# Vector program-order windows around operand preparation and the Strassen products in the first trips of the FFN loop

A Trainium2 kernel in Tile, reviewed for correctness before it was run.

## The reference

~~~python
import math
import jax, jax.numpy as jnp
from jax import lax
import numpy as np
D_MODEL = 1024
BATCH = 1
SEQ = 1024
DEPTH = 1
CHUNK = 64
N_ATTN_HEADS = 8
HEAD_DIM = 64
ATTN_WIDTH = N_ATTN_HEADS * HEAD_DIM
CONV_GROUPS = 8
CONV_WIDTH_CH = 512
CONV_K = 3
Q_BLOCK = 128
FFN_HIDDEN = int(math.ceil(8 * D_MODEL / 3 / 256) * 256)
RMS_EPS = 1e-6
_COLS = [ATTN_WIDTH, ATTN_WIDTH, ATTN_WIDTH, N_ATTN_HEADS,
         CONV_WIDTH_CH, CONV_WIDTH_CH, CONV_WIDTH_CH,
         D_MODEL, D_MODEL]
IN_COLS = sum(_COLS)
_SPLITS = list(np.cumsum(_COLS)[:-1])
kernel_name = "hybrid_shortconv_fox_sandwich_block"
def rmsnorm(x, g):
    xf = x.astype(jnp.float32)
    y = xf * lax.rsqrt(jnp.mean(xf * xf, axis=-1, keepdims=True) + RMS_EPS)
    return (y * g.astype(jnp.float32)).astype(x.dtype)
def causal_depthwise_conv(z, w):
    c = z.shape[-1]
    return lax.conv_general_dilated(
        z, w[:, None, :].astype(z.dtype), window_strides=(1,),
        padding=[(CONV_K - 1, 0)], dimension_numbers=("NWC", "WIO", "NWC"),
        feature_group_count=c)
def forgetting_attention(q, k, v, logf):
    s_len = q.shape[1]
    scale = 1.0 / math.sqrt(q.shape[-1])
    c = jnp.cumsum(logf, axis=1).transpose(0, 2, 1)
    outs = []
    for s0 in range(0, s_len, Q_BLOCK):
        s1 = s0 + Q_BLOCK
        logits = jnp.einsum("bqhd,bkhd->bhqk", q[:, s0:s1], k[:, :s1],
                            preferred_element_type=jnp.float32) * scale
        logits = logits + c[:, :, s0:s1, None] - c[:, :, None, :s1]
        qpos = jnp.arange(s0, s1)[:, None]
        kpos = jnp.arange(s1)[None, :]
        logits = jnp.where(kpos <= qpos, logits, -jnp.inf)
        p = jax.nn.softmax(logits, axis=-1)
        outs.append(jnp.einsum("bhqk,bkhd->bqhd", p.astype(v.dtype), v[:, :s1]))
    return jnp.concatenate(outs, axis=1)
def mixer(h, w_in, b_f, conv_w, w_branch, w_out):
    bsz, s_len, _ = h.shape
    proj = jnp.einsum("bsd,dn->bsn", h, w_in)
    q, k, v, f_logit, g_b, g_c, hc, gate_conv, gate_attn = jnp.split(proj, _SPLITS, axis=-1)
    ya = g_b * causal_depthwise_conv(g_c * hc, conv_w)
    shp = (bsz, s_len, N_ATTN_HEADS, HEAD_DIM)
    logf = jax.nn.log_sigmoid(f_logit.astype(jnp.float32) + b_f.astype(jnp.float32))
    yb = forgetting_attention(q.reshape(shp), k.reshape(shp), v.reshape(shp), logf)
    yb = yb.reshape(bsz, s_len, ATTN_WIDTH)
    ya_d = jnp.einsum("bsc,cd->bsd", ya, w_branch[0])
    yb_d = jnp.einsum("bsc,cd->bsd", yb, w_branch[1])
    merged = jax.nn.sigmoid(gate_conv) * ya_d + jax.nn.sigmoid(gate_attn) * yb_d
    return jnp.einsum("bsd,de->bse", merged, w_out)
def swiglu(h, w_gate_up, w_down):
    gu = jnp.einsum("bsd,df->bsf", h, w_gate_up)
    g, u = jnp.split(gu, 2, axis=-1)
    return jnp.einsum("bsf,fd->bsd", jax.nn.silu(g) * u, w_down)
def setup_inputs(seed: int = 0) -> dict:
    key = jax.random.key(seed)
    ks = jax.random.split(key, 12)
    f32 = jnp.float32
    def nrm(k, shape, fan_in):
        return jax.random.normal(k, shape, f32) * (fan_in ** -0.5)
    def gain(k):
        return 1.0 + 0.05 * jax.random.normal(k, (DEPTH, D_MODEL), f32)
    return {
        "x": jax.random.normal(ks[0], (BATCH, SEQ, D_MODEL), f32),
        "norm_mix_pre": gain(ks[1]),
        "norm_mix_post": gain(ks[2]),
        "w_in": nrm(ks[3], (DEPTH, D_MODEL, IN_COLS), D_MODEL),
        "b_f": 2.0 + 0.5 * jax.random.normal(ks[4], (DEPTH, N_ATTN_HEADS), f32),
        "conv_w": nrm(ks[5], (DEPTH, CONV_K, CONV_WIDTH_CH), CONV_K),
        "w_branch": nrm(ks[6], (DEPTH, 2, ATTN_WIDTH, D_MODEL), ATTN_WIDTH),
        "w_out": nrm(ks[7], (DEPTH, D_MODEL, D_MODEL), D_MODEL),
        "norm_ffn_pre": gain(ks[8]),
        "norm_ffn_post": gain(ks[9]),
        "w_gate_up": nrm(ks[10], (DEPTH, D_MODEL, 2 * FFN_HIDDEN), D_MODEL),
        "w_down": nrm(ks[11], (DEPTH, FFN_HIDDEN, D_MODEL), FFN_HIDDEN),
    }
def reference(x, norm_mix_pre, norm_mix_post, w_in, b_f, conv_w, w_branch, w_out,
              norm_ffn_pre, norm_ffn_post, w_gate_up, w_down):
    for l in range(DEPTH):
        h = rmsnorm(x, norm_mix_pre[l])
        m = mixer(h, w_in[l], b_f[l], conv_w[l], w_branch[l], w_out[l])
        x = x + rmsnorm(m, norm_mix_post[l])
        h = rmsnorm(x, norm_ffn_pre[l])
        f = swiglu(h, w_gate_up[l], w_down[l])
        x = x + rmsnorm(f, norm_ffn_post[l])
    return x
_drawn_inputs = setup_inputs
def setup_inputs(seed=0):
    import zlib
    import numpy as np
    out = dict(_drawn_inputs(seed))
    spreads = {}
    factors = {}
    for name, (base, spread) in spreads.items():
        noise = np.random.default_rng([zlib.crc32(name.encode()), seed]).standard_normal(out[name].shape)
        drawn = base * np.exp(spread * noise) if base else spread * noise
        out[name] = __import__('jax').numpy.asarray(drawn.astype(out[name].dtype))
    for name, factor in factors.items():
        out[name] = (out[name] * factor).astype(out[name].dtype)
    return out
~~~

## The kernel before

This version deadlocked:

~~~text
DeadlockException: Deadlock detected!
Tile c21_7420 (needed by I-7421, InstDMACopy from kernel.py::63) is waiting for a slot of tag 'c21' (without tag= or offset=, a tile's tag is its name) of pool 'f' (bufs=2); all of that tag's slots are held by c21_7209, c21_7320.
Tile raw_7214 (needed by I-7215, InstDMACopy from kernel.py::63) is waiting for a slot of tag 'raw' (without tag= or offset=, a tile's tag is its name) of pool 'w' (bufs=3); all of that tag's slots are held by raw_7112, raw_7114, raw_7212.
Tile lo_7125 (needed by I-7127, InstTensorTensor from kernel.py::63) is waiting for a slot of tag 'lo' (without tag= or offset=, a tile's tag is its name) of pool 'w' (bufs=3); all of that tag's slots are held by lo_7099, lo_7103, lo_7121.
If the tiles on a line above must be live at the same time, raise bufs= for their tag or give some of them another tag.
  line 1822, in kernel: with _tile.TileContext(nc) as tc:
~~~

Parts that the change does not touch are left out, as marked.

~~~python
from collections import defaultdict, deque
from contextlib import ExitStack
from types import SimpleNamespace
import concourse.bass as bass
import concourse.tile as tile
from concourse import mybir
from concourse.masks import make_identity, make_upper_triangular
from concourse._compat import with_exitstack
F32 = mybir.dt.float32
F32R = mybir.dt.float32r
AF = mybir.ActivationFunctionType
ALU = mybir.AluOpType
PSUM = bass.MemoryType.PSUM
DRAM = bass.MemoryType.DRAM
P = 128
S = 1024
D = 1024
KT = D // P
ST = S // P
NC = 512
H = 8
HD = 64
AW = 512
FH = 2816
NF = FH // P
NK = NF // 2
NG = (NK + 1) // 2
EPS = 1e-6
BIG = 1e30
C_Q, C_K, C_V = 0, 512, 1024
C_GB, C_GC, C_HC = 1544, 2056, 2568
C_GATE_C, C_GATE_A = 3080, 4104
VF = AW + H
TAIL = 4
NPRE = 10
# ... lines 36 to 53 left out
):
    n1, n2 = slice(0, NC), slice(NC, S)
    engines = ("tensor", "vector", "scalar", "gpsimd", "sync")
    strict = [()]
    class InOrder:
        def __init__(self, name):
            self.name, self.engine = name, getattr(bass_nc, name)
        def __getattr__(self, name):
            def call(*args, **kw):
                ins = getattr(self.engine, name)(*args, **kw)
                if self.name in strict[0] and ins is not None:
                    tc.keep_in_program_order(ins)
                return ins
# ... lines 67 to 77 left out
    def pool(name, bufs=1, side="left", space=None):
# ... lines 79 to 87 left out
        return stack.enter_context(tc.tile_pool(**kw)), stack.close
# ... lines 89 to 110 left out
    c_dram = dpool.tile([H, S], F32, name="c_dram")
    v_dram = dpool.tile([S, AW], F32, name="v_dram")
    x2_dram = dpool.tile([S, D], F32, name="x2_dram")
    qk_dram = [dpool.tile([2, P, S], F32, name=f"qk_dram{j}") for j in range(4)]
    ya_dram = [dpool.tile([P, S], F32, name=f"ya_dram{m}") for m in range(4)]
    a_dram = {
        o: [dpool.tile([2, P, NC], F32, name=f"a_dram{o}{g}") for g in range(NG)]
        for o in ("A11", "A12", "A22", "S1", "S2", "S3", "S4")
    }
    pre_dram = [dpool.tile([2, P, NC], F32, name=f"pre_dram{f}") for f in range(NPRE)]
    ri_dram = [dpool.tile([2, S], F32, name=f"ri_dram{j}") for j in range(4)]
    wt_dram = [dpool.tile([2, 4, P, 2, NC], F32, name=f"wt_dram{n}") for n in range(2)]
    w22_dram = dpool.tile([2, 4, P, NC], F32, name="w22_dram")
    sg_dram = [dpool.tile([2, P, S], F32, name=f"sg_dram{d}") for d in range(8)]
    ident = cpool.tile([P, P], F32, name="ident")
    make_identity(bass_nc, ident)
    tri = cpool.tile([P, P], F32, name="tri")
    make_upper_triangular(bass_nc, tri)
    ones = cpool.tile([P, P], F32, name="ones")
    nc.vector.memset(ones, 1.0)
    mask = cpool.tile([P, P], F32, name="mask")
    cw = cpool.tile([P, 3, 4], F32, name="cw")
    bf = cpool.tile([P, H], F32, name="bf")
    ff = cpool.tile([P, ST, H], F32, name="ff")
    def pad(p, columns, name):
        p.tile([P, columns], F32, name=name, bufs=1)
    gcol = cpool.tile([P, KT], F32, name="gcol")
    pad(stat, 24, "pad_s")
    def bcast_row(row, p, **kw):
        g = p.tile([P, row.shape[-1]], F32, **kw)
        nc.sync.dma_start(g, row.partition_broadcast(P))
        return g
    def st_tile(name, w=1):
        return stat.tile([P, w], F32, tag=name, name=name)
# ... lines 145 to 165 left out
    def z_tile(name, dt=F32, w=S):
        return zp.tile([P, S], dt, tag="z", name=name, bufs=2)[:, :w]
    h_pool, h_close = pool("h1", side="right")
    def h_pair(name, shape):
        return [h_pool.tile(shape, F32R, name=f"{name}{t}") for t in "hl"]
# ... lines 171 to 179 left out
    def load_x(st):
        xt = ax.tile([P, D], F32, tag="x", name="xt", bufs=3)
# ... lines 182 to 186 left out
    def b12_tile():
        return ap.tile([P, NC + P], F32, tag="b12", name="b12", bufs=2)
    def load_wv():
        k = len(wrs)
        if k < 4:
            wr = ax.tile([P, VF], F32, tag="wr", name="wr", bufs=4)
# ... lines 193 to 195 left out
        wrs.append(wr)
    strict[0] = engines
    gm = ax.tile([P, D], F32, name="gm")
    g8 = gm[:KT, :P]
# ... lines 200 to 208 left out
    wvh = av.tile([P, KT, VF], F32R, name="wvh")
    wvl = av.tile([P, KT, VF], F32R, name="wvl")
    def vs_tile():
        return av.tile([P, VF], F32, tag="vs", name="vs", bufs=2)
    for _ in range(2):
        vs_tile()
    spin = psa.tile([P, 2, NC], F32, tag="pv", name="spin", bufs=2)
    zero = ap.tile([P, 4, P], F32R, tag="b12h", name="zero", bufs=2)
# ... lines 217 to 226 left out
    gps = psa.tile([P, 4, P], F32, tag="mm", name="gps")[:, 0, :KT]
# ... lines 228 to 235 left out
    def norm_sum(st):
        xt = xq.popleft()
        hn = ap.tile([P, D], F32, tag="hn", name="hn", bufs=2)
# ... lines 239 to 250 left out
    def turn(st, hn):
# ... lines 252 to 255 left out
        for q in range(2):
            tp = psa.tile([P, 4, P], F32, tag="mm", name="tp")
# ... lines 258 to 261 left out
        if st < 4:
            if hraw is None:
                hraw = av.tile([P, KT, NC], F32, name="hraw")
# ... lines 265 to 293 left out
        b12h = ap.tile([P, 4, P], F32R, tag="b12h", name="b12h", bufs=2)
        b12l = ap.tile([P, 4, P], F32R, tag="b12l", name="b12l", bufs=2)
# ... lines 296 to 311 left out
    def v_parts(ops, at):
        pv = psa.tile([P, 2, NC], F32, tag="pv", name="pv", bufs=2)
# ... lines 314 to 329 left out
    def v_tile(st, ops):
        pv = psa.tile([P, 2, NC], F32, tag="pv", name="pv", bufs=2)
# ... lines 332 to 354 left out
    hn = ap.tile([P, D], F32, tag="hn", name="hn", bufs=2)
# ... lines 356 to 381 left out
    for st in range(ST):
        ops, rest = cur
        if st == 0:
# ... lines 385 to 387 left out
            pv0 = v_parts(ops, {4: second})
            strict[0] = ("vector", "scalar", "gpsimd")
            sum2 = norm_sum(2)
            rest()
            hn = norm_rest(2, *sum2[:2], rms_scale(sum2[2]))
            v_out(0, pv0)
            nc.gpsimd.dma_start(bf, b_f[0].partition_broadcast(P))
            strict[0] = ()
            continue
        if st + 1 < ST:
# ... lines 398 to 400 left out
        if st + 3 == ST:
            ax_close()
            w0, w0_close = pool("w0", side="right")
            def w0_tile(tag, dt=F32R):
                return w0.tile([P, KT, P], dt, tag=tag, name=tag, bufs=1)
# ... lines 406 to 418 left out
    def wtile(tag, bufs, dt=F32, shape=(P, KT, P)):
        return wpool.tile(list(shape), dt, tag=tag, name=tag, bufs=bufs)
# ... lines 421 to 434 left out
    LO, UP = slice(0, 4), slice(4, 8)
# ... lines 436 to 501 left out
    def bank(psp, name):
        return psp.tile([P, NC], F32, tag="mm", name=name)
# ... lines 504 to 515 left out
    def t_(tmp, name):
        return tmp.tile([P, NC], F32, tag=name, name=name)
# ... lines 518 to 524 left out
    def strassen(w, hb, psp, tmp, p1=None, steps=None):
        def add_(*args):
            if steps is None:
                return add(*args)
            strict[0] = ("vector",)
            add(*args)
            strict[0] = ()
            next(steps)
        b1 = None
# ... lines 534 to 555 left out
    def wo_steps(k):
# ... lines 557 to 564 left out
        copy(h[:, 0], b[:, 1])
        strict[0] = ("vector",)
        sub(a[:, 0], a[:, 1], a[:, 0])
        sub(a[:, 1], b[:, 1], a[:, 1])
# ... lines 569 to 572 left out
        sub(b[:, 0], b[:, 0], b[:, 1])
        strict[0] = ()
        for n, t in enumerate(both):
            yield
            h = flat(w0_tile("h0")).rearrange("p (a b) -> p a b", a=2)
            copy(h, t)
            strict[0] = ("vector",)
            sub(t.bitcast(F32R), t, f32(h))
            strict[0] = ()
            nc.gpsimd.dma_start(wt_dram[n][0, k], f32(h))
            nc.gpsimd.dma_start(wt_dram[n][1, k], t)
# ... lines 584 to 594 left out
    cs_ = t0_.tile([P, H, ST], F32, name="cs_")
    for _ in range(2):
        t0_.tile([P, 2 * ST], F32, tag="rsum", name="rsum", bufs=2)
    rows4 = t0_.tile([P, 4, S], F32, tag="rows4", name="rows4", bufs=1)
# ... lines 599 to 647 left out
    def cb_of(j, e, again=False):
        key = j, e, again
        if key not in cbs:
            if j % 2 and not again:
                cbs[key] = t1.tile([P, S], F32, tag="cb", name="cb", bufs=2)
# ... lines 653 to 677 left out
    def load_v(j):
        if j:
            t = t1.tile([P, ST, P], F32, tag="v", name="v", bufs=2)
# ... lines 681 to 686 left out
    def qk(j, i):
# ... lines 688 to 690 left out
        sps = [pss.tile([P, 2, NC], F32, tag="S", name="sp", bufs=2) for _ in range(1 + wide)]
# ... lines 692 to 715 left out
    def p_tile(t, e):
        if (t, e) not in ps_:
            if t == 1:
                ps_[t, e] = flat(wtile("sx", 1) if e else raw_t())
            else:
                ps_[t, e] = (
                    t1.tile([P, S], F32, tag="p", name="pt", bufs=2) if t % 2 else rows4[:, 2 + e]
# ... lines 723 to 752 left out
    def turn_bank(t, e, half, engine):
# ... lines 754 to 757 left out
        if (t, e) not in ptTs:
            ptTs[t, e] = (
                t1.tile([P, ST, P], F32, tag="pT", name="ptT", bufs=4)
# ... lines 761 to 763 left out
        tps = pss.tile([P, 4, P], F32, tag="T", name="tps", bufs=2)
# ... lines 765 to 777 left out
    NU = len(steps)
    sps, nms, ps_, ptTs = {}, {}, {}, {}
    def step_qk(t):
        j, rows_ = steps[t]
        if j not in rsums:
            rsums[j] = t0_.tile([P, 2 * ST], F32, tag="rsum", name="rsum", bufs=2)
        for i in rows_:
            sps[t, i] = qk(j, i)
    def last_pair(w):
        mb, ma = (pst.tile([P, NC], F32, tag=t, name=t) for t in ("mb", "ma"))
# ... lines 788 to 836 left out
    for ij, (kind, j, _, _) in enumerate(jobs):
# ... lines 838 to 841 left out
        if ij < 2:
            if ij == 0:
                strict[0] = ("vector", "scalar", "sync")
                heads = [
                    prep_first(wcols(a), t) for (_, _, a, _), t in zip(jobs, ((r0, h0, l0), None))
# ... lines 847 to 865 left out
                nc.sync.dma_start(cw, conv_w[0].rearrange("t (c p) -> p t c", p=P))
                strict[0] = ()
            (w, r1), (c11, p1, _) = heads[ij], firsts[ij]
            w = {**w, **(prep_rest(wcols(jobs[ij][3]), r1) if ij else rest0)}
# ... lines 870 to 883 left out
        else:
            w = pairs.get()
            psm_close()
            strict[0] = engines
            pss, pss_close = pool("pss", space=PSUM)
            c11, c12, c21, c22 = last_pair(w)
        if kind == "qk":
            so = c11
            if ij > 1:
                so = pp.tile([P, NC], F32, tag="so", name="so")
# ... lines 894 to 901 left out
        elif kind == "gb":
            for m, parts in ((j, (c11, c12)), (j + 1, (c21, c22))):
                zt = zts.pop(m)
                for n in range(2):
                    o = n * NC
                    ot = pp.tile([P, NC], F32, tag="so", name="ot")
# ... lines 908 to 919 left out
        else:
            so = c11
            strict[0] = ()
            if ij < len(jobs) - 1:
                so = pp.tile([P, NC], F32, tag="so", name="so")
# ... lines 925 to 933 left out
    um = um_pool.tile([P, KT, S], F32, name="um")
    yq, yq_close = pool("yq", side="right")
    yb_pool, yb_close = pool("yb", side="right")
    yb = yb_pool.tile([P, 4, S], F32, name="yb")
    tp_, tp_close = pool("att3")
    def halves_of(n, name="y"):
        return [
            yq.tile([P, 4, NC], F32R, tag=f"y{t}{n}", name=f"{name}{t}{n}", bufs=1) for t in "hl"
        ]
    ya2 = [halves_of(n) for n in range(2)]
    def sg_tile():
        return tp_.tile([P, NC], F32, tag="sg", name="sg", bufs=4)
    t1, t1_close = pool("att1")
    for _ in range(2):
        t1.tile([P, S], F32, tag="p", name="pt", bufs=2)
    strict[0] = engines
    yas = {}
    def load_ya(n, m):
# ... lines 952 to 977 left out
    def branch_a(d, n, psp, tag):
        ns = (n1, n2)[n]
        ps = psp.tile([P, NC], F32, tag=tag, name="pba")
# ... lines 981 to 987 left out
    FILL = [(d, n) for n in range(2) for d in range(2)]
# ... lines 989 to 996 left out
    def inverse_rows(j, psp, tag, bufs=1):
        tr = psp.tile([P, 4, P], F32, tag=tag, name="tr", bufs=bufs)[: 2 * ST, 0, :]
        nc.tensor.transpose(tr, invs[j], ident)
        def drain():
            rT = t1.tile([2 * ST, P], F32, tag="rT", name="rT", bufs=2)
# ... lines 1002 to 1006 left out
            rb = rbs[j] = tp_.tile([P, S], F32, tag="rb", name="rb", bufs=1)
# ... lines 1008 to 1013 left out
    def pv_pair(t):
        j, rows_ = steps[t]
        k0 = 0
        for i in rows_:
            if i % 4 == 3:
                po[0] = pst.tile([P, 4, P], F32, tag="ma", name="po")
# ... lines 1020 to 1176 left out
    yb_split(1, range(4))
    strict[0] = ()
    yb_close()
    wo_pool, wo_close = pool("wo", side="right")
    def wide_op(p, name, n=1):
        shape = [P, 4, NC] if n == 1 else [P, n, 4, NC]
        return [p.tile(shape, F32R, tag=f"{name}{t}", name=f"{name}{t}", bufs=1) for t in "hl"]
# ... lines 1184 to 1186 left out
    w22 = t0_.tile([P, 2, 4, NC], F32R, tag="rows4", name="w22", bufs=1)
# ... lines 1188 to 1247 left out
    for n in range(2):
        ns = slice(n * NC, (n + 1) * NC)
        for d in range(KT):
# ... lines 1251 to 1253 left out
            if d == KT - 1:
                strict[0] = ("scalar",)
                nc.scalar.activation(sg, sg, AF.Sigmoid)
                strict[0] = ()
            ps = psm.tile([P, NC], F32, tag="mm", name="pbb")
            for k in range(4):
# ... lines 1260 to 1286 left out
    def es_tile(name, w=2):
        return es.tile([P, w], F32, tag=f"{name}{w}", name=name, bufs=2)
    nc.sync.dma_start(gcol, norm_ffn_pre[0].rearrange("(k p) -> p k", p=P))
    strict[0] = engines
    nc.scalar.activation(warm, ones[:, 0:1], AF.Sqrt)
    for low in lows:
        low()
    class Rows:
# ... lines 1295 to 1345 left out
        def turn(self):
            both = slice(2 * self.p * P, (2 * self.p + 2) * P)
            for q in range(4):
                tp = psm.tile([P, 2, 2 * P], F32, tag="mm", name="tp")
# ... lines 1350 to 1396 left out
    def both_hi_lo():
        return hi_t(), lo_t()
    hb = []
    def hb_split(n):
        op = wide_op(wo_pool, ("w11", "w21")[n])
        hb.append(op)
        lows = [
            halves(*(t[:, k : k + 2] for t in op), um[:, 4 * n + k : 4 * n + k + 2, n1])
            for k in (0, 2)
        ]
        def low():
            for x in lows:
                x()
        return low
    w = ops0
    prev = None
    for p in range(4):
        more = p < 3
        new = {}
        b2, b3, b1 = (bank(psm, n) for n in ("b2", "b3", "b1"))
        p1, c12, c22 = (t_(fp, n) for n in ("c21", "c12", "c22"))
        prod(b1, w["A11"], wob[B11], True)
        copy(p1, b1)
        if more:
            x, low1 = um_first(p + 1, both_hi_lo)
            new |= x
        else:
            f_load(0)
        prod(b2, w["S2"], wob[T2], True)
        if prev:
            prev.residual()
            prev.squares(1)
        add(c12, p1, b2)
        if more:
            sx = um_sums(p + 1)
            x, lowx = um_x(sx, both_hi_lo)
            new |= x
            x, low4 = um_4(p + 1, sx)
            new |= x
        prod(b3, w["S1"], wob[T1], True)
        add(c22, p1, b3)
        if more:
            low4()
        else:
            hb_split(0)()
            low_f = f_halves(0)
        prod(b1, w["A12"], wob[B21], False)
        if prev:
            prev.squares(0)
        here = Rows(p)
        here.square(0, 0, b1)
        if more:
            low1()
        else:
            low_f()
            f_load(1)
        prod(b2, w["S3"], wob[T3], False)
        add(c22, c22, b2)
        if prev:
            scaled = prev.normed()
            if more:
                lowx()
            if not more:
                low_b = hb_split(1)
            scaled()
        elif more:
            lowx()
        if more:
            x, low2 = um_2(p + 1)
            new |= x
        here.square(1, 1, c22)
        if not more:
            low_b()
            low2 = f_halves(1)
        prod(b3, w["S4"], wob[B22], False)
        add(c12, c12, b3)
        here.square(0, 1, c12)
        prod(b2, w["A22"], wob[T4], False)
        add(p1, p1, b2)
        here.square(1, 0, p1)
        low2()
        here.scale()
        if prev:
            prev.turn()
        here.load_g()
        prev = here
        w = new
    h12, h22 = wide_op(wo_pool, "w12", 2), w22
    h3, h4 = halves_of(0, "h"), halves_of(1, "h")
    hb += [h22, *([t[:, b] for t in h12] for b in range(2)), h3, h4]
    def h2_sums(sl):
        a = slice(sl * P, (sl + 1) * P)
        b = slice(NC + sl * P, NC + (sl + 1) * P)
        b11, b12 = um[:, 0:4, a], um[:, 0:4, b]
        b21, b22 = um[:, 4:8, a], um[:, 4:8, b]
        u = wtile("sx", 1).rearrange("p (t k) s -> p t k s", t=2)
        sub(u[:, 0], b12, b11)
        sub(u[:, 1], b22, u[:, 0])
        srcs = [(*(t[:, :, :, a] for t in h12), u)]
        yield
        for op, x in ((h3, (b22, b12)), (h4, (b21, u[:, 1]))):
            w = t_(fp, "c22").rearrange("p (k s) -> p k s", k=4)
            sub(w, *x)
            srcs.append((*(t[:, :, a] for t in op), w))
        srcs.append((*(t[:, :, a] for t in h22), b22))
        yield
        lows = [halves(*x) for x in srcs]
        yield
        for low in lows:
            low()
        yield
    for f in (2, 3, 5, 6):
        f_load(f)
    f_a(0)
    prev.residual()
    f_split(2)
    f_a(1)
    low_f = f_halves(3)
    sums = h2_sums(0)
    next(sums)
    next(sums)
    low_f()
    next(sums)
    f_b(0)
    next(sums)
    f_load(4)
    f_a(2)
    prev.squares(0, 1)
    f_b(1)
    sums = h2_sums(1)
    next(sums)
    scaled = prev.normed(lambda: next(sums))
    low_f = f_halves(4)
    f_a(3)
    scaled()
    low_f()
    next(sums)
    f_b(2)
    next(sums)
    low_f = f_halves(5)
    f_b(3)
    prev.turn()
    low_f()
    f_load(7)
    f_a(4)
    f_split(6)
    sums = h2_sums(2)
    next(sums)
    next(sums)
    f_a(5)
    next(sums)
    next(sums)
    f_b(4)
    f_load(8)
    f_split(7)
    f_a(6)
    sums = h2_sums(3)
    next(sums)
    next(sums)
    f_b(5)
    f_load(9)
    f_split(8)
    next(sums)
    next(sums)
    f_a(7)
    nc.scalar.activation(warm, prev.rs[:, 1:2], AF.Silu)
    f_b(6)
    f_split(9)
    f_a(8)
    f_b(7)
    f_a(9)
    f_b(8)
    f_b(9)
    es_close()
    strict[0] = ()
    wd = wdn.rearrange("(k h p) d -> h p k d", h=2, p=P)
    def pairs_of(t):
        return flat(t).rearrange("p (a b) -> p a b", a=2)
    def y_slot(f):
        return um[:, 4 * (f // 2 % 2) + f % 2, :]
    def y_sums(k):
        y1, y2 = y_slot(2 * k), y_slot(2 * k + 1)
        u = um[:, 4 * (k % 2) + 2 : 4 * (k % 2) + 4, :].rearrange("p a (b c) -> p (a b) c", b=2)
        ops = dict(A11=y1[:, n1], A12=y2[:, n1], A22=y2[:, n2])
        ops |= {f"S{n + 1}": u[:, n] for n in range(4)}
        add(ops["S1"], y1[:, n2], ops["A22"])
        sub(ops["S3"], ops["A11"], y1[:, n2])
        sub(ops["S2"], ops["S1"], ops["A11"])
        sub(ops["S4"], ops["A12"], ops["S2"])
        for o, t in ops.items():
            nc.gpsimd.dma_start(a_dram[o][k // 2][k % 2], t)
    rest = Pairs([f_src(f) for f in range(NPRE)], prep_rest_alone)
    whole = Pairs([f_src(f) for f in range(NPRE, NF)])
    for f in range(NF):
        if f < NPRE:
            g1 = z_tile("c11")
            p1 = t_(fp, "c21") if f else g1[:, n2]
            g1 = g1[:, n1]
            nc.gpsimd.dma_start(p1, pre_dram[f][0])
            nc.gpsimd.dma_start(g1, pre_dram[f][1])
            strict[0] = ("vector",) if f < 2 else ()
            w = rest.get()
            if f:
                strict[0] = ()
            _, g2, u1_, u2 = strassen(w, hb, psm, fp, p1)
        else:
            g1, g2, u1_, u2 = strassen(whole.get(), hb, psm, fp)
        if f == NPRE - 1:
            whole.q.append(whole.prep(*whole.srcs.popleft()))
        yf = y_slot(f)
        sgs = z_tile("sgf")
        for g, u, ns in ((g1, u1_, n1), (g2, u2, n2)):
            sg = sgs[:, ns]
            strict[0] = ("scalar", "vector") if f == 0 else ()
            nc.scalar.activation(sg, g, AF.Silu)
            mul(yf[:, ns], sg, u)
            strict[0] = ()
        if f % 2:
            y_sums(f // 2)
        if f == NF - 2:
            ra, rb = pairs_of(raw_t()), pairs_of(raw_t())
            nc.sync.dma_start(ra, a_dram["A11"][0].rearrange("k p c -> p k c"))
            nc.sync.dma_start(rb, wd[0][:, 0:2, n1])
            down0 = [(pairs_of(hi_t()), pairs_of(lo_t())) for _ in range(2)]
            split(*down0[0], ra)
            split(*down0[1], rb)
    fp_close()
    t0_close()
    wo_close()
    yq_close()
    gp, gp_close = pool("g")
    for _ in range(4):
        gp.tile([P, D], F32, tag="x2", name="x2t", bufs=4)
    tl = [gp.tile([P, 2, NC], F32, name=f"tl{g}") for g in range(3)]
    gfo = bcast_row(norm_ffn_post[0], gp, name="gfo")
    tk = [gp.tile([P, 2, NC], F32, name=f"tk{g}") for g in range(NG)]
    tl += [gp.tile([P, 2, NC], F32, name=f"tl{g}") for g in range(3, NG)]
    count = {"raw": 0, "ops": 1}
    SETS = TAIL
    def cut(t, g):
        return t[:, : min(2, NK - 2 * g)]
    def g_tile(tag, bufs, dt=F32):
        return gp.tile([P, 2, NC], dt, tag=tag, name=tag, bufs=bufs)
    def d_raw():
        count["raw"] += 1
        n = count["raw"]
        return pairs_of(raw_t()) if n < 3 or n % 2 else g_tile("graw", 4)
    def d_ops():
        n = count["ops"] % SETS
        count["ops"] += 1
        hi = [
            pairs_of(hi_t()) if 2 * n + x < 4 else g_tile("ghi", 2 * SETS - 4, F32R)
            for x in range(2)
        ]
        lo = [
            pairs_of(lo_t()) if 2 * n + x < 3 else g_tile("glo", 2 * SETS - 3, F32R)
            for x in range(2)
        ]
        return (hi[0], lo[0]), (hi[1], lo[1])
    def load_w(h, cols, g, t=None):
        t = cut(d_raw() if t is None else t, g)
        nc.sync.dma_start(t, wd[h][:, 2 * g : min(2 * g + 2, NK), cols])
        return t
    def moving(o, g):
        k, l = cut(tk[g], g), cut(tl[g], g)
        if o == "B11":
            load_w(0, n1, g, k)
            return k, None
        if o == "B21":
            w = load_w(1, n1, g)
            def then():
                if g == 0:
                    load_w(0, n1, g, k)
                sub(k, load_w(0, n2, g), k)
            return w, then
        if o == "T1":
            def then():
                load_w(1, n2, g, l)
                sub(k, l, k)
            return k, then
        if o == "B22":
            def then():
                load_w(0, n1, g, l)
                sub(l, k, l)
            return l, then
        if o == "T2":
            return k, lambda: sub(k, load_w(1, n1, g), k)
        return l if o == "T3" else k, None
    def prep_down(a, b, g):
        ra = cut(d_raw(), g)
        nc.sync.dma_start(
            ra, a_dram[a][g].rearrange("k p c -> p k c")[:, : min(2, NK - 2 * g)]
        )
        rb, then = moving(b, g)
        ha, hb_ = d_ops()
        ha, hb_ = (tuple(cut(t, g) for t in x) for x in (ha, hb_))
        split(*ha, ra)
        split(*hb_, rb)
        if then is not None:
            then()
        return ha, hb_
    prods = [
        ("A11", "B11"), ("A12", "B21"), ("S1", "T1"), ("S4", "B22"),
        ("S2", "T2"), ("S3", "T3"), ("A22", "T4"),
    ]
    jobs_d = deque([(a, b, g) for a, b in prods for g in range(NG)][1:])
    ready = deque([down0])
    def get_down():
        while jobs_d and len(ready) < 3:
            ready.append(prep_down(*jobs_d.popleft()))
        return ready.popleft()
    def banks():
        return [bank(psm, "pd") for _ in range(4)]
    def down(acc, ops, k, sl, start, stop, first):
        (ah, al), (bh, bl) = ops
        ss = slice(sl * P, (sl + 1) * P)
        kw = {} if first else dict(skip_group_check=True)
        mm3(
            acc[sl], (ah[:, k, ss], al[:, k, ss]), (bh[:, k, :], bl[:, k, :]),
            start, stop, **kw,
        )
    def product(acc, first, done, tail=1, between=None):
        for g in range(NG - tail):
            ops = get_down()
            for k in range(min(2, NK - 2 * g)):
                for sl in range(4):
                    at = 2 * g + k
                    down(acc, ops, k, sl, first and at == 0, at == NK - 1, first)
            if between and g < 4:
                between(g)
        if between:
            for g in range(NG - tail, 4):
                between(g)
        late = [(g, get_down()) for g in range(NG - tail, NG)]
        for sl in range(4):
            for g, ops in late:
                for k in range(min(2, NK - 2 * g)):
                    down(acc, ops, k, sl, False, 2 * g + k == NK - 1, first)
            done(sl)
    def quarter(slot):
        return [um[:, slot + sl // 2, (sl % 2) * NC : (sl % 2 + 1) * NC] for sl in range(4)]
    p1, c22, c11, c12 = (quarter(s_) for s_ in (4, 6, 0, 2))
    def wide(name, w=4):
        return gp.tile([P, w], F32, name=name)
    sums = {n: wide(f"sum_{n}") for n in ("c11", "c12", "c22", "c21", "both", "rest")}
    pad(gp, 80, "pad_g")
    def sq_scale(o, c, key, sl):
        junk = gp.tile([P, NC], F32, tag="junk", name="junk", bufs=2)
        nc.scalar.activation(junk, c, AF.Square, accum_out=sums[key][:, sl : sl + 1])
        mul(o, c, gfo[:, n1 if key in ("c11", "c21") else n2])
    def load_x2(tile_):
        xt = gp.tile([P, D], F32, tag="x2", name="x2t", bufs=4)
        nc.sync.dma_start(xt, x2_dram[tile_ * P : (tile_ + 1) * P, :])
        return xt
    def finish(tile_, xt, rs, parts):
        for ns, c in parts:
            nc.vector.scalar_tensor_tensor(c, c, rs, xt[:, ns], op0=ALU.mult, op1=ALU.add)
            nc.sync.dma_start(o2d[tile_ * P : (tile_ + 1) * P, ns], c)
    rs0, xts0 = [], []
    def rows_0(sl):
        if sl == 0:
            for t in range(4):
                xts0.append(load_x2(t))
                sq_scale(c12[t], c12[t], "c12", t)
            add(sums["both"], sums["c11"], sums["c12"])
            rs0.append(rms_scale(sums["both"], None, wide, 4))
        finish(sl, xts0[sl], rs0[0][:, sl : sl + 1], ((n1, c11[sl]), (n2, c12[sl])))
    xts1 = []
    def rows_1(sl):
        xts1.append(load_x2(4 + sl))
        sq_scale(c22[sl], c22[sl], "c22", sl)
        if sl == 3:
            nc.vector.tensor_scalar(
                sums["rest"], sums["c22"], 1.0 / D, EPS, op0=ALU.mult, op1=ALU.add
            )
    def last(sl):
        sq_scale(p1[sl], xb[sl], "c21", sl)
        one = slice(sl, sl + 1)
        rs = rms_scale(sums["c21"][:, one], sums["rest"][:, one])
        finish(4 + sl, xts1[sl], rs, ((n2, c22[sl]), (n1, p1[sl])))
    def to(dst, how, *src):
        return lambda sl: how(dst[sl], *(t[sl] for t in src))
    xb = banks()
    product(xb, True, to(p1, copy, xb))
    yb_ = banks()
    product(yb_, True, to(c11, add, p1, yb_))
    zb = banks()
    product(zb, True, to(c22, copy, zb))
    product(
        zb, False, to(c12, copy, zb),
        between=lambda sl: sq_scale(c11[sl], c11[sl], "c11", sl),
    )
    product(xb, False, to(c12, add, c12, xb))
    product(xb, False, to(c22, add, c22, xb), between=rows_0)
    product(xb, False, last, TAIL, rows_1)
    gp_close()
    psm_close()
    um_close()
    z_close()
_INS = [
    "x", "norm_mix_pre", "norm_mix_post", "w_in", "b_f", "conv_w", "w_branch", "w_out",
    "norm_ffn_pre", "norm_ffn_post", "w_gate_up", "w_down",
]
_OUTS = [((1, S, D), "float32")]
def kernel(**inputs):
# ... lines 1802 to 1810 left out
    for name in _INS:
        a = _np.ascontiguousarray(inputs[name])
        arrays[f"in_{name}_dram"] = a
        args.append(
            nc.dram_tensor(
# ... lines 1816 to 1818 left out
    for i, (shape, dtype) in enumerate(_OUTS):
        dt = _mybir.dt.from_np(_np.dtype(dtype))
        args.append(nc.dram_tensor(f"out_{i}_dram", shape, dt, kind="ExternalOutput").ap())
# ... lines 1822 to 1826 left out
~~~

## The change

The FFN loop finishes the first `NPRE` column blocks from products parked in `pre_dram`, prefetching one block's split operands ahead of use. The author pins parts of the VectorE stream to program order in the first two trips, so that the scheduler drains the opening products promptly. The edit leaves trip 0's preparation free and pins trip 0's Strassen sums. It also pins trip 1's preparation and leaves everything later to the scheduler.

~~~diff
--- before.py
+++ after.py
@@ -1593,12 +1593,11 @@
             p1 = t_(fp, "c21") if f else g1[:, n2]
             g1 = g1[:, n1]
             nc.gpsimd.dma_start(p1, pre_dram[f][0])
             nc.gpsimd.dma_start(g1, pre_dram[f][1])
-            strict[0] = ("vector",) if f < 2 else ()
+            strict[0] = ("vector",) if f == 1 else ()
             w = rest.get()
-            if f:
-                strict[0] = ()
+            strict[0] = ("vector",) if f == 0 else ()
             _, g2, u1_, u2 = strassen(w, hb, psm, fp, p1)
         else:
             g1, g2, u1_, u2 = strassen(whole.get(), hb, psm, fp)
         if f == NPRE - 1:
~~~

## The check

The check is the build for the chip, then a run in the instruction-level simulator with its race detector on. The run must end, and the outputs must be finite and agree with the reference within bounds. The ways it can end:

A. it passes
B. a data race: two accesses to the same memory (SBUF, PSUM or DRAM) that nothing orders, a PSUM bank conflict among them
C. a semaphore race: a wait that different increments can meet, or an increment or clear that is not ordered with a wait and can change what the wait sees
D. deadlock or hang: instructions wait on each other for ever, whether the build finds the cycle, the simulator stops, or the run times out
E. NaN or inf turns up in an output or on the way
F. wrong values: finite, but they differ from the reference by more than the check allows
G. a read of memory that was never written or still holds another tile's data, or an access out of bounds
H. the build refuses the kernel: no space, an operand or instruction that the hardware rules do not allow, or a check of the builder such as low-precision accumulation
I. the chip stops the program with an error

## The review, before the run

The edit changes no operand, shape or dtype. It changes only which VectorE instructions reach `tc.keep_in_program_order(ins)`. The leading risk is therefore another ordering cycle.

**What the old report says.** The tile numbers show the structure.
- `raw_7112`/`raw_7114` and `raw_7212`/`raw_7214` lie 100 apart and belong to consecutive preparations.
- `lo_7099`/`lo_7103` and `lo_7121`/`lo_7125` lie 22 apart. That fits trip 0's `rest.get()` preparing two blocks, f=0 and then f=1.
- `c21_7209`, `c21_7320` and `c21_7420` are then `p1` of trips 1, 2 and 3. The gap of 111 against 100 is `y_sums` after odd f: five sums or differences plus seven DMAs would be about 12.

**The old cycle.** `lo` has three slots. Block 0 holds two and `lo_7121` holds the third, so the subtraction into `lo_7125` waits until block 0's products release a slot. Those products likely share a few PSUM banks, as the `b1`, `b2`, `b3` reuse in the p loop suggests. The Trainium skill's PSUM page forbids TensorE and VectorE in one bank and quadrant at once, so a later product must wait for the add that empties its bank. The adds were pinned behind the `lo_7125` subtraction. That closes a cycle, and the `raw` and `c21` waits follow from it.

**Trip 0 now.** `strict[0] = ("vector",) if f == 1 else ()` leaves both preparations unpinned. Block 0's adds are pinned, but nothing in the unpinned preparation chains them to the `lo_7125` subtraction. They can run while `lo_7125` waits. Block 0 then finishes, `lo_7099` and `lo_7103` are released, and `lo_7125` gets a slot.

**Trip 1 now.** `rest.get()` prepares block 2, pinned after trip 0's adds and `mul`s.
- Its first `lo` takes the second slot that block 0 frees.
- Its second `lo` needs `lo_7121`, so it waits for block 1's products.
- Block 1's adds are unpinned, because the second assignment gives `()` at f=1. They can pass the waiting subtraction.
- `raw_7214` needs `raw_7112`, which is released by block 1's unpinned preparation.
- The single `sx` buffer, if preparation uses it, passes from block 1 to block 2 the same way.

No step of block 1 depends on block 2.

**Other rings.**
- `z` has two slots. Trip 0 takes `c11` and `sgf`, and trip 1's `c11` waits for trip 0's `mul`s, which do not wait for trip 1.
- `c21` has two slots, and trip 0 uses none because its `p1` is half of the `z` tile. Trip 3 waits for trip 1, which can complete.
- `c12` and `c22` have two slots each and turn over per trip.

**Leakage of the flag.** At f=0 the flag stays on through `strassen`, which returns `add(*args)` untouched when `steps is None`. The Silu loop sets it next and clears it. From f=2 on both assignments give `()`, and no visible later statement pins VectorE again.

**Data and numerics.** `pre_dram`, `a_dram` and the `um` slots keep their writers, readers and tracked dependencies. PSUM start flags and fp32r splits are unchanged. Reordering independent work does not alter the arithmetic order inside one product. No uninitialised read or bounds change arises.

**Least trusted place.** The first `strassen` under `("vector",)` at f=0 deserves the least trust. The argument needs `keep_in_program_order` not to put a marked instruction behind every earlier VectorE instruction. If a marked add also had to follow every earlier VectorE instruction, it would again sit behind the `lo_7125` subtraction and the build would report the same deadlock. Per-instruction marking suggests the narrower meaning, but the method's body is not shown, nor are `Pairs.get` and `prep_rest_alone`.

Chances: A 77%, B 1%, C 1%, D 16%, E 1%, F 2%, G 1%, H 1%, I 0%.

Forecast: A

## The result

The version passed the check.

## Why

Comparing the two versions window by window isolates the cause. Before, `("vector",) if f < 2` covered trip 0's `rest.get()`. The flag was cleared only `if f:`, so it also covered trip 0's `strassen`, and on trip 1 only the preparation. After, trip 1 is unchanged and trip 0's `strassen` is still marked. The only thing that lost its mark is trip 0's `rest.get()`. That version deadlocked and this one passes, so the mark on that call was necessary to the deadlock.

**Placing the tiles.**
- Tiles and instructions appear to share one counter (`raw_7214` is needed by I-7215). `lo_7099`/`lo_7103` and `lo_7121`/`lo_7125` lie 22 apart, too close to have a whole trip of about 100 between them, which points to one call preparing two blocks.
- `c21_7209` comes after them. From there to `c21_7320` is 111, and to `c21_7420` another 100. The extra 11 equals `y_sums`: one `add`, three `sub` and seven DMAs, which run only after odd `f`.
- Trip 0 allocates no `c21` in this loop, so the three are trips 1, 2 and 3. The double preparation is then trip 0's `rest.get()`, before `c21_7209`.

**The `lo` ring, 3 slots.** In code order the holders `lo_7099`, `lo_7103` (block 0) and `lo_7121` (block 1) come first, then the waiter `lo_7125`, and only then trip 0's products, which read the first two.
- Before: trip 0's marked sums stood after the marked I-7127. I-7127 waited for a block 0 slot. If the products needed banks that those sums drain, the loop closed.
- Now: none of trip 0's preparation is marked, so nothing chains trip 0's sums to I-7127.

**Trip 1.** `("vector",) if f == 1 else ()` still marks block 2's preparation.
- `lo_7125` and block 2's first `lo` use up the two slots block 0 frees. Block 2's second `lo` then needs a slot that block 1 holds (`lo_7121` or `lo_7125`), which block 1's products read.
- The next assignment, `("vector",) if f == 0 else ()`, gives `()` on trip 1. Trip 1's sums may therefore run ahead of that waiting preparation.
- Leaving the flag on through trip 1's `strassen` would put its sums behind a subtraction that waits on its own products, the same shape as the old cycle. That variant was not run.

**`raw` and `c21`.** `raw_7214` waits for a slot of `raw_7112`, `raw_7114` or `raw_7212`, all earlier in code. `c21_7420` of trip 3 waits for a slot of trip 1 or 2. Both can follow from the stuck `lo_7125`: `raw` clears once block 1's preparation finishes, and `c21` once trip 1 has then run as well.

**After trip 0.** The Silu loop sets the flag and then writes `strict[0] = ()`. From trip 2 both assignments give `()`.

**Values.** Only ordering marks changed, and the passing run covers races, finiteness and agreement.

**Not settled.** The body of `keep_in_program_order`, the `psm` bank count, `Pairs.get` and `prep_rest_alone` are in left-out lines or not shown. The PSUM link of the cycle is therefore inferred, and so is I-7127's place on VectorE, since the report does not name its engine. No run shows whether the remaining marks on trips 0 and 1 are needed, or what they do for speed.

## On a chip

The simulator pass leaves open how long the kernel takes on a chip and whether ScalarE's `AF.Silu`, `AF.Sigmoid` and `AF.Sqrt` keep the outputs within the bound there. The Trainium skill's "ScalarE: Activation LUTs" page says these results come from table fits that are not fp32-exact. How the simulator evaluates them is not shown.

## The review in hindsight

The forecast was right. The deciding step was separating preparation from sums in each trip: for trip 0, "leaves both preparations unpinned", and for trip 1, "Block 1's adds are unpinned, because the second assignment gives `()` at f=1."

One count is wrong. The review gave `y_sums` as "five sums or differences plus seven DMAs would be about 12". The code has one `add` and three `sub`, so four plus seven is 11. That matches 111 against 100 exactly and makes the trip numbers firmer than the review claimed.

The review also never laid the old and new windows side by side. Doing so shows that trip 1's marks are identical in both versions and that trip 0's `rest.get()` alone changed, which is a shorter route to the same answer.

Its doubt, "If a marked add also had to follow every earlier VectorE instruction", was the proper one to name. The passing build speaks against that reading, though it does not show the method's body.

## What to carry to other kernels

When instructions are marked to keep program order, check every marked instruction that waits for a tile slot. If the slot is freed by work that depends on a later marked instruction on the same engine, the marks can close a cycle. When a change rearranges such marks, list for each trip what was marked before and after, since several edited lines can reduce to one real difference. Give extra care to a trip that prepares the next block before it issues its own products, because that preparation can wait for slots which those products free.
